# A change to a kernel

A Trainium2 kernel in raw Bass. Each change is traced through the code before it is run; then its result is given, and at the end why.

## The inputs

From the reference program:

~~~python
D_MODEL = 1024
BATCH = 1
SEQ = 512
DEPTH = 2
N_MIXERS = 2
N_GLA = (DEPTH + 1) // 2
N_POOL = DEPTH // 2
EPS = 1e-6
D_FF = 2816
GLA_HEADS = 4
GLA_KD = D_MODEL // 2
GLA_VD = D_MODEL
GLA_DK = GLA_KD // GLA_HEADS
GLA_DV = GLA_VD // GLA_HEADS
GATE_RANK = 16
GATE_TAU = 16.0
CHUNK = 64
POOL_WINDOWS = (2, 4, 8, 16)
POOL_GROUPS = len(POOL_WINDOWS)
POOL_GC = D_MODEL // POOL_GROUPS
MEM_LEN = 256
X_HEADS = 4
X_DH = D_MODEL // X_HEADS
kernel_name = "hybrid_gla_pool_macaron_memxattn"
_drawn_inputs = setup_inputs
def setup_inputs(seed: int = 0) -> dict:
    key = jax.random.key(seed)
    ks = iter(jax.random.split(key, 40))
    def nrm(shape, fan_in):
        return jax.random.normal(next(ks), shape, jnp.float32) * (fan_in ** -0.5)
    def gain(shape):
        return 1.0 + 0.02 * jax.random.normal(next(ks), shape, jnp.float32)
    def small(shape):
        return 0.01 * jax.random.normal(next(ks), shape, jnp.float32)
    D = D_MODEL
    return {
        "x": jax.random.normal(next(ks), (BATCH, SEQ, D), jnp.float32),
        "mem": jax.random.normal(next(ks), (BATCH, MEM_LEN, D), jnp.float32),
        "n_ffn1": gain((DEPTH, D)),
        "ffn1_w_gu": nrm((DEPTH, D, 2 * D_FF), D),
        "ffn1_w_down": nrm((DEPTH, D_FF, D), D_FF),
        "n_mix": gain((DEPTH, D)),
        "gla_w_in": nrm((N_GLA, D, 2 * GLA_KD + 2 * GLA_VD), D),
        "gla_w_g1": nrm((N_GLA, D, GATE_RANK), D),
        "gla_w_g2": nrm((N_GLA, GATE_RANK, GLA_KD), GATE_RANK),
        "gla_b_g": small((N_GLA, GLA_KD)),
        "gla_onorm": gain((N_GLA, GLA_DV)),
        "gla_w_out": nrm((N_GLA, GLA_VD, D), GLA_VD),
        "pool_w": nrm((N_POOL, POOL_GROUPS, POOL_GC, POOL_GC), POOL_GC),
        "pool_b": small((N_POOL, POOL_GROUPS, POOL_GC)),
        "pool_scale": gain((N_POOL, D)),
        "n_xattn": gain((DEPTH, D)),
        "n_mem": gain((DEPTH, D)),
        "x_w_q": nrm((DEPTH, D, D), D),
        "x_w_kv": nrm((DEPTH, D, 2 * D), D),
        "x_w_o": nrm((DEPTH, D, D), D),
        "n_ffn2": gain((DEPTH, D)),
        "ffn2_w_gu": nrm((DEPTH, D, 2 * D_FF), D),
        "ffn2_w_down": nrm((DEPTH, D_FF, D), D_FF),
        "n_final": gain((D,)),
    }
def setup_inputs(seed=0):
    import zlib
    import numpy as np
    out = dict(_drawn_inputs(seed))
    spreads = {}
    factors = {'n_ffn1': 4.032,
     'gla_b_g': 8.0,
     'gla_onorm': 5.109,
     'pool_b': 8.0,
     'pool_scale': 19.359,
     'n_xattn': 8.0,
     'n_mem': 8.0,
     'n_ffn2': 6.351,
     'n_final': 8.442}
    for name, (base, spread) in spreads.items():
        noise = np.random.default_rng([zlib.crc32(name.encode()), seed]).standard_normal(out[name].shape)
        drawn = base * np.exp(spread * noise) if base else spread * noise
        out[name] = __import__('jax').numpy.asarray(drawn.astype(out[name].dtype))
    for name, factor in factors.items():
        out[name] = (out[name] * factor).astype(out[name].dtype)
    return out
~~~

## The kernel

This version passes the check below. Parts that the changes do not touch are left out, as marked.

~~~python
from collections import namedtuple
from contextlib import ExitStack
import concourse.bass as bass
from concourse import mybir
F32 = mybir.dt.float32
F32R = mybir.dt.float32r
I32 = mybir.dt.int32
ALU = mybir.AluOpType
ACT = mybir.ActivationFunctionType
AX_X = mybir.AxisListType.X
P = 128
KB = 1024
def trunk(nc, io, out):
    _, SEQ, D = io.x.shape
    MEM = io.mem.shape[1]
    D_FF = io.ffn1_w_down.shape[1]
    T = SEQ // P
    C = D // P
    FC = D_FF // P
    HEADS = 4
# ... lines 21 to 25 left out
    DH = D // HEADS
    MT = MEM // P
# ... lines 28 to 34 stand in the diff
    HALF = FC // 2
    HALF_GROUPS = ((0, 6), (6, 5))
    KH, TH = C // 2, SEQ // 2
    PLAIN_FIRST = (4, 2, 2, 2)
    PRODUCTS = 7
    P1, P5, P6, P4, P2, P7, P3 = range(PRODUCTS)
# ... lines 41 to 46 left out
    DOWN_ORDER = (P1, P2, P5, P6, P3, P7, P4)
    DOWN_GROUPS = ((0, 4), (4, 4), (8, 3))
    DOWN_TILES = ((0, 2), (2, 2), (4, 2), (6, 2), (8, 2), (10, 1))
    PER = len(DOWN_TILES)
    LAST_TILE = PER * PRODUCTS
# ... lines 52 to 55 left out
    at, slot_end, slot_rows, area, loaded, mixed_slots, mixed_first = {}, [], [], [], [], [], {}
# ... lines 57 to 59 left out
    def place(name, parts, outs, rows=0, mixed=False, loads=1):
        at[name] = Place(len(slot_end), placed["parts"], placed["outs"])
# ... lines 62 to 72 left out
    def seven(n):
        return RUNS[n] == 1
# ... lines 75 to 79 left out
        for part in range(RUNS[n]):
# ... lines 81 to 100 left out
        for pair in range(4):
# ... lines 102 to 115 left out
        for pair in range(4):
# ... lines 117 to 130 left out
        for pair in range(4):
# ... lines 132 to 137 left out
        for pair in range(2):
# ... lines 139 to 152 left out
    def mixed_end(n, part):
        return mixed_first[n, part] + mixed_count(n, part)
# ... lines 155 to 163 left out
        return sum(not seven(i) for i in range(n))
    def tile(i, q):
        return PER * DOWN_ORDER.index(i) + q
# ... lines 167 to 170 left out
    def down_part(n):
        return PARTS if n == 3 else at["tile", n, 0].part
# ... lines 173 to 181 left out
    TRANSFERS = transfers_before(len(mixed_slots))
    H_BASE = {0: 0, 1: 8, 2: 16, 3: 24, 4: 32, 6: 40, 7: 48}
    ctx = ExitStack()
    with ctx:
        def sb(name, shape, dt=F32):
            return ctx.enter_context(nc.sbuf_tensor(name, shape, dt))
        def sem(name):
            return ctx.enter_context(nc.semaphore(name))
# ... lines 190 to 198 stand in the diff
        TURNED = (0, 2)
        o_scratch = nc.dram_tensor("o_scratch", [len(TURNED), T, DV, P], F32).ap()
# ... lines 201 to 205 left out
        raw = sb("raw", [P, 2, C, COLS])
        w_hi, w_lo = sb("w_hi", [P, 2, C, COLS], F32R), sb("w_lo", [P, 2, C, COLS], F32R)
        rms = sb("rms", [P, SEQ])
# ... lines 209 to 211 left out
        with nc.sbuf_tensor("acc_parts", [P, 2, SEQ], F32R) as acc_parts:
# ... lines 213 to 239 left out
        def region(name, offset, shape, dt=F32):
            with ExitStack() as e:
                if offset:
                    e.enter_context(nc.sbuf_tensor(f"below_{name}", [P, offset // 4], F32))
                return e.enter_context(nc.sbuf_tensor(name, shape, dt))
# ... lines 245 to 249 left out
        s_hi, s_lo = region("s_hi", 0, [P, 4, KH, TH], F32R), region("s_lo", 16 * KB, [P, 4, KH, TH], F32R)
# ... lines 251 to 254 left out
        half_hi, half_lo = region("half_hi", 44 * KB, [P, HALF, SEQ], F32R), region("half_lo", 66 * KB, [P, HALF, SEQ], F32R)
# ... lines 256 to 260 left out
        S = region("S", 52 * KB, [P, 2, DV])
# ... lines 262 to 294 left out
        def p_all_stored(n):
            by_act = sum(which in STORED_BY_ACT for which in BY_BLOCKS[:n + 1])
            if BY_BLOCKS[n] in STORED_BY_ACT:
# ... lines 298 to 304 stand in the diff
        def p_raw(h):
            return p_tok[:, h, :, :].rearrange("p t m -> p (t m)").rearrange("p (a s) -> p a s", a=MT)
        up = region("up", 0, [P, 4, PAD + SEQ])
# ... lines 308 to 313 left out
        band = region("band", 88 * KB, [P, 2, 2, BAND])
# ... lines 315 to 320 stand in the diff
        w_rest = region("w_rest", 32 * KB, [P, 3, SEQ])
        final_gain = region("final_gain", 38 * KB, [P, D])
        mid = region("mid", 44 * KB, [P, FC, SEQ])
        first_hi_forms = region("first_hi_forms", 88 * KB, [P, 4, TH], F32R)
        first_lo_forms = region("first_lo_forms", 92 * KB, [P, 4, TH], F32R)
# ... lines 326 to 328 left out
        ps = ctx.enter_context(nc.psum_tensor("ps", [P, 8, 512], F32))
# ... lines 330 to 350 left out
        sig = namedtuple("Semaphores", names)(*[sem(name) for name in names.split()])
        raw_loaded = [sem("raw_loaded_even"), sem("raw_loaded_odd")]
# ... lines 353 to 356 left out
        OPENED = 16
        T1_OPENED, T3_OPENED = 16 * len(rows), 112
        OUTER_LOADED = 16 * transfers_before(len(mixed_slots))
        FORM_SUMS = OPENED + 16 * len(FEEDS)
        TOKEN_SQUARES = ((0, 0), (0, 1), (1, 0), (1, 1), (1, 2), (1, 3), (0, 2), (0, 3))
        U4_SEEDED, C11_TAKEN, C22_READY, C12_TAKEN, C21_TAKEN, GATED = range(6)
# ... lines 363 to 370 stand in the diff
                return (sig.x_in_act if m % 2 else sig.x_in_dve), m // 2 + 1
            if f in AFTER_SEVEN:
# ... lines 373 to 427 left out
        def product_count(m, i):
            if i == P4 and first_of_run(m) or m == len(mixed_slots):
                return OPENED + PRODUCTS * m
# ... lines 431 to 444 stand in the diff
        RAW_AT = {(P1, 0): 0, (P1, 1): 1, (P2, 0): 2, (P2, 1): 3, (P3, 0): 4, (P3, 1): 5}
# ... lines 446 to 456 stand in the diff
            return x_scaled_odd if f in AFTER_SEVEN and kk % 2 else x_scaled
# ... lines 458 to 482 left out
        def down_form_source(n, k):
            i, q = DOWN_ORDER[k // PER], k % PER
            k0, nrows = DOWN_TILES[q]
            first = k0 + (HALF if i in (P2, P4, P3) else 0)
            return mid[:, first:first + nrows, row_tokens(n, i in (P4, P5, P6))]
# ... lines 488 to 506 left out
        def _(sp):
# ... lines 508 to 562 left out
            def load_ffn(n):
# ... lines 564 to 573 left out
                for part in range(RUNS[n]):
                    for s in run_slots(n, part):
# ... lines 576 to 578 left out
                        if w in mixed_slots and by_transfer(mixed_slots.index(w)):
# ... lines 580 to 582 left out
                              .then_inc(raw_loaded[w % 2], 16)
                            sp.dma_start(raw[:, w % 2, KH:, P:], both[:, KH:, 1, s * P:(s + 1) * P])\
                              .then_inc(raw_loaded[w % 2], 16)
                            continue
                        if s < 2 and n > 0 and seven(n - 1):
                            sp.wait_ge(sig.w_lo_ready, first_tile(n - 1) + tile(P7, 2 * s + 1) + 1)
                        else:
                            sp.wait_ge(sig.w_lo_ready, w - 1)
# ... lines 591 to 643 left out
        def _(pool):
# ... lines 645 to 677 left out
            def store_x(m):
                pool.wait_ge(sig.x_blocks_ready, m - 3)
                to = x_scratch.rearrange("(b i) f -> i b f", i=32)
                for a in range(4):
                    f0 = m * P + 32 * a
                    pool.dma_start(to[:, :, f0:f0 + 32],
# ... lines 684 to 690 stand in the diff
            def add_squares(f, ms=None):
                for m in ms or range(C):
                    pool.wait_ge(sig.sq_ready, C * (f - 1) + m + 1)
                    if m == 0:
                        if f > 1:
                            pool.wait_ge(sig.norm_summed, f - 1)
                        if f == 2:
                            pool.wait_ge(sig.at_lo_ready, HEADS)
                        nc.gpsimd.tensor_copy(acc[:], sq[:, 0, :]).then_inc(sig.sq_added, 1)
                    else:
                        pool.wait_ge(sig.sq_added, C * (f - 1) + m)
                        nc.gpsimd.tensor_tensor(acc[:], acc[:], sq[:, m % 2, :], ALU.add).then_inc(sig.sq_added, 1)
# ... lines 703 to 714 left out
            def turn_x():
                to = x_scratch.rearrange("(b i) f -> i b f", i=32)
                for m in range(C):
# ... lines 718 to 720 left out
                    for a in range(4):
                        f0 = m * P + 32 * a
                        pool.dma_start(to[:, :, f0:f0 + 32],
                                       x_blocks[32 * a:32 * (a + 1), m % 4, :].rearrange("i (b j) -> i b j", j=32))\
                            .then_inc((sig.x_stored_even, sig.x_stored_odd)[m // 2 % 2], 16)
                for l in range(C + 2, mixed_count(3, 0)):
# ... lines 727 to 734 stand in the diff
                            .then_inc(sig.x_turned, 16)
# ... lines 736 to 749 left out
            def memory_store():
                columns_of = mem_scratch.rearrange("(b i) t -> i b t", i=32)
                for mt in range(MT):
                    pool.wait_ge(sig.blocks_ready, mt + 1)
                    for a in range(4):
                        tokens_of = slice(mt * P + 32 * a, mt * P + 32 * (a + 1))
                        pool.dma_start(columns_of[:, :, tokens_of],
                                       mem_blocks[32 * a:32 * (a + 1), mt, :].rearrange("i (b j) -> i b j", j=32))\
                            .then_inc(sig.mem_stored, 16)
# ... lines 759 to 768 left out
            def add_run(n, part):
                for l in range(2, mixed_count(n, part)):
                    add_outer(n, part, l)
# ... lines 772 to 812 left out
# ... lines 813 to 823 stand in the diff
# ... lines 824 to 827 left out
            pool.dma_start(rms_scratch.rearrange("t p -> (t p)").unsqueeze(0), rms[0:1, :]).then_inc(sig.tok_loaded, 16)
# ... lines 829 to 834 stand in the diff
            pool.wait_ge(sig.mem_stored, MT * 4 * 16)
            pool.wait_ge(sig.qin_ready, HEADS)
            pool.wait_ge(sig.decay_ready, HEADS)
# ... lines 838 to 865 left out
        def _(pe):
# ... lines 867 to 925 left out
            def norm(f):
# ... lines 927 to 937 left out
                last.then_inc(sig.norm_summed, 1)
            def down_ready(n, k):
                i, last_slot = DOWN_ORDER[k // PER], mixed_end(n, 0) - 1
                pe.wait_ge(sig.form_lo_ready, FORMS_DONE[n] + k + 1)
# ... lines 942 to 947 stand in the diff
                        pe.wait_ge(sig.mixed_dve_step, dve_step(last_slot, C21_TAKEN))
                    if i in (P6, P3, P7):
                        pe.wait_ge(sig.evacuated, evacuated_after(n, {P6: P1, P3: P5, P7: P6}[i]))
# ... lines 951 to 954 left out
            def down_by_token():
                for k, js in [(k, range(2)) for k in range(BY_BLOCK)] + [(k, (j,)) for j in range(2)
                                                                         for k in range(BY_BLOCK, LAST_TILE)]:
# ... lines 958 to 964 stand in the diff
                        for n in range(nrows):
                            last = down_three(to, (left_hi[:, n, ts], left_lo[:, n, ts]), (hi[:, n, :], lo[:, n, :]),
                                              i in (P1, P2, P5, P4) and (q, n) == (0, 0), (q, n) == (PER - 1, nrows - 1))
                        last.then_inc(sig.part_done, 1)
            def down_by_column(n):
                for k in range(LAST_TILE):
# ... lines 971 to 977 stand in the diff
                        for r in range(nrows):
                            last = down_three(to, (hi[:, r, cs], lo[:, r, cs]), (right_hi[:, r, :], right_lo[:, r, :]),
# ... lines 980 to 1067 left out
            def mixed_slot(n, part, l, j=None):
# ... lines 1069 to 1080 left out
                if m > 0:
# ... lines 1082 to 1089 stand in the diff
                block_product(n, m, P6, b)
# ... lines 1091 to 1400 left out
        def _(act):
            def hi_part(out_ap, in_ap, **kw):
                return nc.scalar.activation(out_ap, in_ap, ACT.Copy, **kw)
# ... lines 1404 to 1426 left out
            def scale_x(f, kk):
                n = KH * FEEDS.index(f) + kk
                act.wait_ge(*x_final(f, kk))
                if f in AFTER_SEVEN:
                    act.wait_ge(sig.form_lo_ready, FORMS_DONE[AFTER_SEVEN[f]] + tile(P7, PER))
                    if kk >= 2:
                        act.wait_ge(sig.x_sum_step, OPENED + 4 * (n - kk) + 3 * (kk - 1))
                elif kk > 0:
                    act.wait_ge(sig.x_sum_step, OPENED + 4 * n)
                elif n > 0:
                    act.wait_ge(sig.form_lo_ready, form_count(mixed_first[n // KH, 0], P4))
                hi_part(x_scaled_of(f, kk)[:], x[:, kk, :], scale=gain(f, kk)).then_inc(sig.x_scaled_ready, 1)
# ... lines 1439 to 1540 left out
            def opening():
# ... lines 1542 to 1547 left out
                for c in range(2):
                    act.wait_ge(sig.evacuated, at["gu", 0, 0].out + c + 1)
# ... lines 1550 to 1558 stand in the diff
                x_sums_hi(0, 3)
                split_next(at["gu", 0, 2].slot)
            def ffn(n, between=None):
# ... lines 1562 to 1569 left out
                for part in range(RUNS[n]):
# ... lines 1571 to 1577 left out
                    for pair in range(C // 2):
                        split_next(at["down", n, part, pair, 0].slot)
                        w = at["down", n, part, pair, 1].slot
                        if part == 1:
                            feed(f, 2 * pair)
                            feed(f, 2 * pair + 1)
# ... lines 1584 to 1593 stand in the diff
                i, q = DOWN_ORDER[k // PER], k % PER
                g, last_slot = q // 2, mixed_end(n, 0) - 1
# ... lines 1596 to 1612 left out
            def down_form_hi(n, k):
# ... lines 1614 to 1618 left out
                elif i in (P5, P4):
                    act.wait_ge(sig.mixed_dve_step, dve_step(last_slot, GATED))
# ... lines 1621 to 1633 stand in the diff
# ... lines 1634 to 1637 left out
# ... lines 1638 to 1648 stand in the diff
# ... lines 1649 to 1661 left out
            def feed_after_products(n):
# ... lines 1663 to 1666 left out
# ... lines 1667 to 1682 stand in the diff
# ... lines 1683 to 1697 left out
# ... lines 1698 to 1704 stand in the diff
# ... lines 1705 to 1716 left out
            def sums_hi(f):
                if f == SUM_FEEDS[0]:
                    hi_part(mean_r[:], mean_d[:])
                act.wait_ge(sig.sq_added, C * f)
                hi_part(acc_hi, acc[:]).then_inc(sig.acc_hi_ready, 1)
            def norm_roots(f):
                if f in SUM_FEEDS:
                    sums_hi(f)
                norm_root(f)
# ... lines 1726 to 1818 left out
            def memory_scale():
                act.wait_ge(sig.mem_loaded, 16)
                for mt in range(MT):
                    nc.scalar.activation(mem_blocks[:, mt, :], mem_tok[:, mt, :], ACT.Square,
                                         scale=float(D) ** -0.5, accum_out=mem_rms[:, mt:mt + 1])\
                      .then_inc(sig.mem_squared, 1)
                act.wait_ge(sig.mem_squared, MT)
                nc.scalar.activation(mem_rms[:], mem_rms[:], ACT.Sqrt, bias=eps[:]).then_inc(sig.mem_root, 1)
                act.wait_ge(sig.mem_rms_ready, 1)
                for mt in range(MT):
                    nc.scalar.activation(mem_tok[:, mt, :], mem_tok[:, mt, :], ACT.Copy,
                                         scale=mem_rms[:, mt:mt + 1]).then_inc(sig.mem_scaled, 1)
# ... lines 1831 to 1853 left out
            def band_split():
# ... lines 1855 to 1857 left out
# ... lines 1858 to 1864 stand in the diff
# ... lines 1865 to 1965 left out
            def gates_split():
                act.wait_ge(gates_loaded, 112)
                hi_part(g1_hi, g1[:].unsqueeze(2).broadcast_to([P, C, 3, RANK])).then_inc(sig.g_hi_ready, 1)
                hi_part(g2_all[:], g2[:]).then_inc(sig.g_hi_ready, 1)
# ... lines 1970 to 1994 left out
            scale_x(0, 0)
# ... lines 1996 to 2002 stand in the diff
# ... lines 2003 to 2093 left out
        def _(dve):
            def lo_part(out_ap, value, hi):
                return nc.vector.tensor_tensor(out_ap, value, hi.bitcast(F32), ALU.subtract)
# ... lines 2097 to 2159 left out
            def sum_x_first(f, kk):
                done = OPENED + 4 * KH * FEEDS.index(f) + 3 * kk
                low, high, sums, scaled = slice(0, TH), slice(TH, SEQ), x_sums_early[:, kk], x_scaled_of(f, kk)
                dve.wait_ge(sig.x_scaled_ready, OPENED + KH * FEEDS.index(f) + kk + 1)
                nc.vector.scalar_tensor_tensor(sums[:, 0, :], x[:, kk + KH, high], gain(f, kk + KH), scaled[:, high],
                                               ALU.mult, ALU.subtract).then_inc(sig.x_sum_step, 1)
                nc.vector.tensor_tensor(sums[:, 2, :], scaled[:, low], scaled[:, high], ALU.subtract)\
                  .then_inc(sig.x_sum_step, 1)
                dve.wait_ge(sig.x_sum_step, done + 1)
                nc.vector.scalar_tensor_tensor(sums[:, 1, :], sums[:, 0, :], -1.0, scaled[:, low],
                                               ALU.mult, ALU.subtract).then_inc(sig.x_sum_step, 1)
# ... lines 2171 to 2281 left out
                    nc.vector.tensor_tensor(t[:, s % 2, :], ps[:, at["gu", n, s].out % 4, :], rms[:], ALU.mult)\
# ... lines 2283 to 2378 left out
            def opening():
# ... lines 2380 to 2384 left out
                for c in range(2):
                    dve.wait_ge(sig.part_done, p0 + c + 1)
                    nc.vector.tensor_tensor(t[:, c, :], ps[:, (o0 + c) % 4, :], rms[:], ALU.mult)\
                      .then_inc(sig.evacuated, 1)
                sum_x(0, 1)
# ... lines 2390 to 2402 stand in the diff
                sum_columns(0)
# ... lines 2404 to 2407 left out
            def ffn(n, between=None):
# ... lines 2409 to 2416 left out
                for part in range(RUNS[n]):
# ... lines 2418 to 2420 left out
                    def residual(m):
# ... lines 2422 to 2427 left out
                        if part == 1:
# ... lines 2429 to 2436 stand in the diff
                    if seven(n):
                        down_products(n)
                        continue
                    for pair in range(C // 2):
# ... lines 2441 to 2446 left out
                        for m in (2 * pair, 2 * pair + 1):
                            residual(m)
                            if part == 1:
# ... lines 2450 to 2460 stand in the diff
                            band_split()
            def part(name, c):
                dve.wait_ge(sig.part_done, at[name].part + c + 1)
# ... lines 2464 to 2469 left out
            def sums_lo(f):
                dve.wait_ge(sig.acc_hi_ready, SUM_FEEDS.index(f) + 1)
                lo_part(acc_lo, acc[:], acc_hi).then_inc(sig.acc_lo_ready, 1)
            def norm_inverses(f):
                if f in SUM_FEEDS:
                    sums_lo(f)
                norm_inverse(f)
# ... lines 2477 to 2494 left out
            def spread_rms(f):
                dve.wait_ge(sig.rms_spread, SPREAD_FEEDS.index(f) + 1)
                nc.vector.tensor_copy(rms[:], ps[:, 4, :]).then_inc(sig.norm_ready, 1)
                dve.wait_ge(sig.norm_ready, RMS_FEEDS.index(f) + 1)
# ... lines 2499 to 2505 stand in the diff
                lo_part(down_w(n, w_lo, k), down_source(n, k), down_w(n, w_hi, k)).then_inc(sig.w_lo_ready, 1)
            def down_form_lo(n, k):
                i, q = DOWN_ORDER[k // PER], k % PER
                row_sums, before = ROW_SUMS[n]
# ... lines 2510 to 2516 stand in the diff
                ks, first, second = slice(k0, k0 + nrows), row_tokens(n, False), row_tokens(n, True)
                dve.wait_ge(sig.form_lo_ready, FORMS_DONE[n] + tile(P5, q) + 1)
                nc.vector.tensor_tensor(mid[:, ks, second], mid[:, ks, second], mid[:, ks, first], ALU.subtract)\
                  .then_inc(ROW_SUMS[n][0], 1)
# ... lines 2521 to 2577 left out
            def down_products(n):
                if n == 3:
                    nc.vector.tensor_scalar_mul(rms_neg[:], rms_tok[:], -0.5).then_inc(sig.tok_ready, 1)
                    dve.wait_ge(sig.tok_ready, len(TOK_FEEDS) + 1)
# ... lines 2582 to 2588 stand in the diff
                        down_lo(n, k)
# ... lines 2590 to 2596 left out
                        third_form(n, k - tile(P3, 1))
# ... lines 2598 to 2604 stand in the diff
                        early_gained(0)
# ... lines 2606 to 2617 left out
            def feed_after_products(n):
# ... lines 2619 to 2635 stand in the diff
                    sum_x_last(f, kk)
# ... lines 2637 to 2640 left out
                sum_four(first)
# ... lines 2642 to 2649 stand in the diff
                nc.vector.tensor_tensor(acc[:], acc[:], square_of(f, m), ALU.add).then_inc(sig.sq_added, 1)
# ... lines 2651 to 2719 left out
            def entering_q(h):
# ... lines 2721 to 2723 left out
# ... lines 2724 to 2729 stand in the diff
                        dve.wait_ge(sig.s_lo_ready, 3 * h + max(n - 1, 0))
# ... lines 2731 to 2768 left out
            def o_turned(h):
                dve.wait_ge(sig.evacuated, at[f"c{h}"].out + 2)
# ... lines 2771 to 2777 stand in the diff
                    bank = 6 + c if h == 1 else None if h in TURNED else part(f"t{h}", c)
# ... lines 2779 to 2797 left out
            def memory_scale():
                dve.wait_ge(sig.mem_root, 1)
                nc.vector.reciprocal(mem_rms[:], mem_rms[:]).then_inc(sig.mem_rms_ready, 1)
            def memory_blocks():
                for mt in range(MT):
                    dve.wait_ge(sig.mem_scaled, mt + 1)
                    nc.vector.transpose(mem_blocks[:, mt, :], mem_tok[:, mt, :]).then_inc(sig.blocks_ready, 1)
# ... lines 2805 to 2960 left out
            def pooled_lo(g):
# ... lines 2962 to 2964 left out
                lo_part(p_lo[:, gs, :], means[g][:, :, PAD:], p_hi[:, gs, :]).then_inc(sig.p_lo_ready, 1)
            def band_split():
# ... lines 2967 to 2973 stand in the diff
# ... lines 2974 to 3014 left out
            lo_part(w_lo[:, 1, C // 2:, :], raw[:, 1, C // 2:, :], w_hi[:, 1, C // 2:, :]).then_inc(sig.w_lo_ready, 1)
            nc.vector.tensor_copy(x[:, C - 2, :], ps[:, IN_BANK[C - 2], :]).then_inc(sig.x_in_dve, 1)
            dve.wait_ge(sig.x_in_act, 4)
# ... lines 3018 to 3025 stand in the diff
            dve.wait_ge(sig.gt_hi_ready, 1)
            lo_part(gt_all[GR:2 * GR, :], gt[GR:2 * GR, :], gt_all[GR:2 * GR, :]).then_inc(sig.gt_lo_ready, 1)
# ... lines 3028 to 3147 left out
def kernel(**inputs):
# ... lines 3149 to 3153 left out
    for name, value in inputs.items():
        array = np.ascontiguousarray(value)
        arrays[f"in_{name}"] = array
        io[name] = nc.dram_tensor(f"in_{name}", array.shape, mybir.dt.from_np(array.dtype), kind="ExternalInput").ap()
# ... lines 3158 to 3162 left out
~~~

## The check

Each version is built for the chip and then run in the instruction-level simulator with its race detector on. The run must end, and the outputs must be finite and agree with the reference within bounds. A version can fail by a data race, a semaphore race, a deadlock, NaN or inf, wrong values, a read of memory that it has not written, or a refusal by the build. The simulator fills memory that was never written with NaN and refuses most reads of bytes that still belong to an earlier tile. The race detector takes semaphore waits and drains, with what follows from them, as order. Queue order serves between TensorE's matmuls and transposes, except in the row-tile case below; on another engine it does not order a compute instruction's write after an earlier compute instruction's read, whatever the distance. It also counts as data races, when nothing orders them, two engines on one PSUM bank and 32-partition quadrant, reads included; two matmuls from different row tiles of one tiling mode into one bank and quadrant; and two Pool instructions in which different Q7 cores both read or both write the same 16 partitions, the cores being counted from each operand's start partition. A wait on an engine's compute instruction covers its earlier compute instructions. Most reads of SBUF or PSUM bytes last written under another tensor's name are refused, padding included.

## Change 1, to the kernel above

~~~diff
--- before.py
+++ after.py
@@ -28,7 +28,7 @@
     EPS = 1e-6
     WINDOWS = (2, 4, 8, 16)
     PAD = WINDOWS[-1]
-    RUNS = (2, 1, 2, 1)
+    RUNS = (1, 1, 2, 1)
     COLS = 256
     assert (SEQ, D, DK, DV, MT, FC) == (512, 1024, P, 2 * P, 2, 22)
     FEEDS = (0, 3, 4, 7)
@@ -190,9 +190,8 @@
         x = sb("x", [P, C, SEQ])
         with ExitStack() as early:
             xg_blocks = early.enter_context(nc.sbuf_tensor("xg_blocks", [P, C // 2, SEQ], F32))
-            mem_tok = early.enter_context(nc.sbuf_tensor("mem_tok", [P, MT, D], F32))
+            early.enter_context(nc.sbuf_tensor("between_blocks", [P, MT, D], F32))
             x_turned = early.enter_context(nc.sbuf_tensor("x_turned", [P, T, SEQ], F32))
-            mem_blocks = early.enter_context(nc.sbuf_tensor("mem_blocks", [P, MT, D], F32))
         with ExitStack() as last_run:
             w_chain = last_run.enter_context(nc.sbuf_tensor("w_chain", [P, HALF, SEQ], F32))
         h_hi, h_lo = sb("h_hi", [P, C, SEQ], F32R), sb("h_lo", [P, C, SEQ], F32R)
@@ -298,7 +297,7 @@
                 return sig.p_stored_by_act, 64 * by_act
             return sig.p_stored, 64 * (len(TURNED) + n + 1 - by_act)
         def p_all_loaded(n):
-            return (sig.p_loaded_even, sig.p_loaded_odd)[n % 2], 32 * (n // 2 + 1) + 16 * (n >= HEADS)
+            return (sig.p_loaded_even, sig.p_loaded_odd)[n % 2], 32 * (n // 2 + 1) + 16 * (1 + (n >= HEADS))
         p_blocks = sq[:].rearrange("p a n -> p (a n)")
         def p_columns(n):
             return p_scratch[n].rearrange("t (b i) s -> i (t b) s", i=32)
@@ -315,6 +314,7 @@
         first_hi = region("first_hi", 90 * KB + 512, [P, 2, SEQ], F32R)
         later_hi = region("later_hi", 94 * KB + 512, [P, 2, BAND], F32R)
         first_lo = region("first_lo", 95 * KB + 768, [P, 2, PAD], F32R)
+        mem_tok, mem_blocks = region("mem_tok", 44 * KB, [P, MT, D]), region("mem_blocks", 52 * KB, [P, MT, D])
         x_scaled_odd = region("x_scaled_odd", 48 * KB, [P, SEQ])
         x_sums_early = region("x_sums_early", 50 * KB, [P, KH, 4, TH])
         x_blocks = region("x_blocks", 88 * KB, [P, 4, SEQ])
@@ -363,8 +363,8 @@
         SEEDED, P5_TAKEN, LOW_SILU = 1, 2, 3
         block = ctx.enter_context(nc.Block())
         FEED_AFTER = (1, 4, 5)
-        X_COUNTED = (1, 5, 6)
-        AFTER_SEVEN = {4: 1}
+        X_COUNTED = (5, 6)
+        AFTER_SEVEN = {1: 0, 4: 1}
         X_OUT = {2: ("OUT", 1, 0), 3: ("xo", 0, 0), 7: ("xo", 1, 0)}
         def x_final(f, m):
             if f == 0:
@@ -431,14 +431,17 @@
             return OPENED + PRODUCTS * m + i + int(first_of_run(m) and i < P4)
         FORMS_DONE = {n: form_count(mixed_end(n, 0), P4) for n in range(4) if seven(n)}
         PRODUCTS_DONE = {n: OPENED + PRODUCTS * mixed_end(n, 0) for n in FORMS_DONE}
-        CHAIN_ADDED = {1: ((sig.mem_stored, 64 * MT), (sig.tok_loaded, 32), (sig.gain_loaded, 0)),
-                       3: ((sig.t1_added, T1_OPENED + 16 * TRANSFERS), (sig.p_loaded_even, 112), (sig.p_loaded_odd, 112))}
-        T3_ADDED = {1: ((sig.o_loaded, 64), (sig.p_loaded_even, 64), (sig.p_loaded_odd, 64)),
-                    3: ((sig.t3_added, T3_OPENED + 16 * TRANSFERS), (sig.o_loaded, 80), (sig.x_turned, 80))}
-        REST_LOADED = {1: (sig.gt_lo_ready, 1), 3: (sig.x_sums_ready, OPENED + KH * len(FEEDS))}
-        CHAIN_LOADED = {1: ((sig.gate_neg, 2), (sig.gate_log, 2), (sig.gate_ln, 2)),
+        CHAIN_ADDED = {0: ((sig.x_stored_even, 0), (sig.x_stored_odd, 0), (sig.x_turned, 0)),
+                       1: ((sig.mem_stored, 64 * MT), (sig.tok_loaded, 32), (sig.gain_loaded, 0)),
+                       3: ((sig.t1_added, T1_OPENED + 16 * TRANSFERS), (sig.p_loaded_even, 128), (sig.p_loaded_odd, 128))}
+        T3_ADDED = {0: ((sig.o_loaded, 0), (sig.p_loaded_even, 0), (sig.p_loaded_odd, 0)),
+                    1: ((sig.o_loaded, 80), (sig.p_loaded_even, 80), (sig.p_loaded_odd, 80)),
+                    3: ((sig.t3_added, T3_OPENED + 16 * TRANSFERS), (sig.o_loaded, 96), (sig.x_turned, 48 + 80))}
+        REST_LOADED = {0: (sig.mask_ready, 1), 1: (sig.gt_lo_ready, 1), 3: (sig.x_sums_ready, OPENED + KH * len(FEEDS))}
+        CHAIN_LOADED = {0: ((sig.x_in_dve, 4), (sig.identity_ready, 1), (sig.consts_ready, 4)),
+                        1: ((sig.gate_neg, 2), (sig.gate_log, 2), (sig.gate_ln, 2)),
                         3: ((sig.x_in_act, 4), (sig.first_w_hi, PIECES), (sig.t1_loaded, OPENED + 16 * TRANSFERS))}
-        ROW_SUMS = {1: (sig.z_biased, HEADS), 3: (sig.x_sum_step, FORM_SUMS)}
+        ROW_SUMS = {0: (sig.first_cols_done, 1), 1: (sig.z_biased, HEADS), 3: (sig.x_sum_step, FORM_SUMS)}
         def down_bank(n, i, j):
             first = 0 if n == 3 else down_out(n, 0) % 4
             return {P1: 4, P6: 4, P7: 4, P2: 6, P5: first, P3: first, P4: 2 - first}[i] + j
@@ -446,11 +449,13 @@
         def down_w(n, parts, k):
             spot = (2 * down_area(n) + k) % 4
             return wide(parts[:, spot // 2])[:, 2 * (spot % 2):2 * (spot % 2) + DOWN_TILES[k % PER][1], :]
-        def down_forms(first, parts, k):
-            nrows, at_k = DOWN_TILES[k % PER][1], 2 * ((k - 2) % 2)
-            if k < 2:
+        def extra_forms(n):
+            return 2 if n > 0 else 0
+        def down_forms(n, first, parts, k):
+            nrows, at_k = DOWN_TILES[k % PER][1], 2 * (k % 2)
+            if k < extra_forms(n):
                 return first[:, 2 * k:2 * k + nrows, :]
-            return parts[:, (k - 2) % 8 // 2, at_k:at_k + nrows, :]
+            return parts[:, (k - extra_forms(n)) % 8 // 2, at_k:at_k + nrows, :]
         def square_of(f, m):
             return (t if f in AFTER_SEVEN and m % 4 >= 2 else sq)[:, m % 2, :]
         def x_scaled_of(f, kk):
@@ -684,7 +689,7 @@
                                    xg_blocks[32 * a:32 * (a + 1), m - 4, :].rearrange("i (b j) -> i b j", j=32))\
                         .then_inc((sig.x_stored_even, sig.x_stored_odd)[m // 2 % 2], 16)
             def load_x_turned(g, done):
-                pool.wait_ge((sig.x_stored_even, sig.x_stored_odd)[g], 2 * 4 * 16)
+                pool.wait_ge((sig.x_stored_even, sig.x_stored_odd)[g], 48 + 2 * 4 * 16)
                 fs, of = (slice((2 * n + g) * 2 * P, (2 * n + g + 1) * 2 * P) for n in (0, 1))
                 pool.dma_start(x_turned[:, :, fs], x_scratch.rearrange("(t p) f -> p t f", p=P)[:, :, of])\
                     .then_inc(done, 16)
@@ -727,8 +732,8 @@
                     add_outer(3, 0, l)
                     if l in X_BACK:
                         half, pair = divmod(X_BACK.index(l), 2)
-                        pool.wait_ge(sig.x_stored_even, (C + 4) * 2 * 16)
-                        pool.wait_ge(sig.x_stored_odd, (C + 4) * 2 * 16)
+                        pool.wait_ge(sig.x_stored_even, 48 + (C + 4) * 2 * 16)
+                        pool.wait_ge(sig.x_stored_odd, 48 + (C + 4) * 2 * 16)
                         hs, tokens_of = slice(half * SEQ, (half + 1) * SEQ), slice(2 * pair, 2 * pair + 2)
                         pool.dma_start(x_by_token[:, tokens_of, hs],
                                        x_scratch.rearrange("(t p) f -> p t f", p=P)[:, tokens_of, hs])\
@@ -813,11 +818,9 @@
             for part in range(6):
                 pool.dma_start(g2[part * RANK:(part + 1) * RANK, :], io.gla_w_g2[0]).then_inc(gates_loaded, 16)
             add_run(0, 0)
-            add_run(0, 1)
-            pool.wait_ge(sig.product_done, OPENED + PRODUCTS * mixed_end(0, 1))
+            add_down_sums(0)
+            pool.wait_ge(sig.form_lo_ready, FORMS_DONE[0] + tile(P7, PER))
             pool.dma_start(mem_tok[:], io.mem[0].rearrange("(t p) d -> p t d", p=P)).then_inc(sig.mem_loaded, 16)
-            memory_store()
-            add_squares(1)
             pool.wait_ge(sig.norm_summed, 1)
             nc.gpsimd.memset(scan_mask[:], 1.0).then_inc(sig.scanmask_ready, 1)
             pool.wait_ge(sig.scanmask_ready, 1)
@@ -829,6 +832,7 @@
             pool.wait_ge(sig.tok_loaded, 16)
             pool.dma_start(rms_tok[:], rms_scratch.rearrange("t p -> p t"), allow_slow_non_contiguous=True)\
                 .then_inc(sig.tok_loaded, 16)
+            memory_store()
             store_o(0)
             load_o(0)
             store_o(2)
@@ -942,6 +946,8 @@
                 pe.wait_ge(sig.w_lo_ready, first_tile(n) + k + 1)
                 if k % PER == 0:
                     if i == P2:
+                        if n == 0:
+                            pe.wait_ge(sig.cols_ready, 2)
                         pe.wait_ge(sig.mixed_dve_step, dve_step(last_slot, C11_TAKEN))
                         pe.wait_ge(sig.mixed_act_step, act_step(last_slot, P5_TAKEN))
                     if i in (P5, P4):
@@ -958,7 +964,7 @@
                     i, q = DOWN_ORDER[k // PER], k % PER
                     down_ready(3, k)
                     hi, lo = down_w(3, w_hi, k), down_w(3, w_lo, k)
-                    left_hi, left_lo = down_forms(first_hi_forms, s_hi, k), down_forms(first_lo_forms, s_lo, k)
+                    left_hi, left_lo = down_forms(3, first_hi_forms, s_hi, k), down_forms(3, first_lo_forms, s_lo, k)
                     nrows = DOWN_TILES[q][1]
                     for j in js:
                         to, ts = ps[:, down_bank(3, i, j), :], slice(j * P, (j + 1) * P)
@@ -971,7 +977,7 @@
                     i, q = DOWN_ORDER[k // PER], k % PER
                     down_ready(n, k)
                     hi, lo = down_w(n, w_hi, k), down_w(n, w_lo, k)
-                    right_hi, right_lo = down_forms(first_hi_forms, s_hi, k), down_forms(first_lo_forms, s_lo, k)
+                    right_hi, right_lo = down_forms(n, first_hi_forms, s_hi, k), down_forms(n, first_lo_forms, s_lo, k)
                     nrows = DOWN_TILES[q][1]
                     for c in range(C // 2):
                         to, cs = ps[:, down_bank(n, i, c // 2), c % 2 * TH:(c % 2 + 1) * TH], slice(c * P, (c + 1) * P)
@@ -1082,8 +1088,6 @@
                     pe.wait_ge(sig.mixed_act_step, count(3, act_step(m - 1, P5_TAKEN)))
                 if (part, l) == (0, 0):
                     pe.wait_ge(sig.x_sums_ready, OPENED + KH * (n + 1))
-                if (n, part, l) == (0, 1, 0):
-                    pe.wait_ge(sig.cols_ready, 2)
                 block_product(n, m, P5, 7)
                 form_ready(P6)
                 pe.wait_ge(sig.mixed_act_step, count(3, act_step(m, SEEDED)))
@@ -1550,9 +1554,6 @@
                     nc.scalar.activation(t[:, c, :], t[:, c, :], ACT.Silu).then_inc(sig.silu_done, 1)
                 x_sums_hi(0, 1)
                 scale_x(0, 2)
-                for c in range(2):
-                    act.wait_ge(sig.evacuated, at["gu", 0, 1].out + c + 1)
-                    hi_part(half_hi[:, c, :], t[:, c, :]).then_inc(sig.mid_hi_ready, 1)
                 split_next(at["gu", 0, 1].slot)
                 x_sums_hi(0, 2)
                 scale_x(0, 3)
@@ -1584,10 +1585,6 @@
                             split_next(w)
                         elif pair < 3:
                             split_next(w)
-                        if (n, part, pair) == (0, 0, 1):
-                            gates_split()
-                        if (n, part, pair) == (0, 1, 0):
-                            memory_scale()
                         if (n, part, pair) == (2, 1, 1):
                             band_split()
             def down_hi(n, k):
@@ -1621,13 +1618,14 @@
                     act.wait_ge(row_sums, before + HALF)
                 else:
                     act.wait_ge(row_sums, before + HALF + PER * (P6, P3, P7).index(i) + q + 1)
-                if k < 2 and n == 3:
-                    act.wait_ge(sig.x_turned, 16 + 64)
-                elif 2 <= k < 10:
-                    act.wait_ge(sig.product_done, product_count(last_slot, (P5, P6, P7, P3)[(k - 2) // 2]))
-                elif k >= 10:
-                    act.wait_ge(sig.part_done, down_part(n) + 2 * (k - 7))
-                hi_part(down_forms(first_hi_forms, s_hi, k), down_form_source(n, k)).then_inc(sig.form_hi_ready, 1)
+                in_ring = k - extra_forms(n)
+                if in_ring < 0 and n == 3:
+                    act.wait_ge(sig.x_turned, 48 + 16 + 64)
+                elif 0 <= in_ring < 8:
+                    act.wait_ge(sig.product_done, product_count(last_slot, (P5, P6, P7, P3)[in_ring // 2]))
+                elif in_ring >= 8:
+                    act.wait_ge(sig.part_done, down_part(n) + 2 * (k - 7 + 2 - extra_forms(n)))
+                hi_part(down_forms(n, first_hi_forms, s_hi, k), down_form_source(n, k)).then_inc(sig.form_hi_ready, 1)
             def down_products(n):
                 down_hi(n, 3)
                 for k in range(LAST_TILE):
@@ -1638,11 +1636,14 @@
                     if k + 4 < LAST_TILE:
                         down_form_hi(n, k + 4)
                     if n < 3:
+                        if k == 4 and n == 0:
+                            gates_split()
                         if k == 12:
                             nc.scalar.activation(idle[:], eps[:], ACT.Sqrt)
                         if k == LAST_TILE - 2:
-                            scale_x(FEED_AFTER[n], 0)
-                            scale_x(FEED_AFTER[n], 1)
+                            if n == 1:
+                                scale_x(FEED_AFTER[n], 0)
+                                scale_x(FEED_AFTER[n], 1)
                             feed_square(FEED_AFTER[n], 0)
                         continue
                     if k == 18:
@@ -1667,16 +1668,24 @@
                 for m in range(KH):
                     act.wait_ge(*x_final(f, m))
                     feed_hi(f, m)
-                scale_x(f, 2)
+                if n == 1:
+                    scale_x(f, 2)
                 split_hi(w % 2, area[w], loaded[w], slot_end[w - 3], C)
-                scale_x(f, 3)
+                if n == 1:
+                    scale_x(f, 3)
                 for m in range(KH, C):
                     act.wait_ge(*x_final(f, m))
                     feed_hi(f, m)
                 for m in range(KH, C):
                     feed_square(f, m)
+                if n == 0:
+                    sums_hi(f)
                 split_hi((w + 1) % 2, area[w + 1], loaded[w + 1], slot_end[w - 1], C)
+                if n == 0:
+                    memory_scale()
                 norm_root(f)
+                if n == 0:
+                    return
                 for kk in range(KH):
                     x_sums_hi(f, kk)
             def token_out(tt):
@@ -1698,7 +1707,8 @@
             def feed_square(f, m):
                 act.wait_ge(*x_final(f, m))
                 if f in AFTER_SEVEN:
-                    act.wait_ge(sig.sq_added, C * (f - 1) + max(m - 3, 0))
+                    if C * (f - 1) + m > 3:
+                        act.wait_ge(sig.sq_added, C * (f - 1) + max(m - 3, 0))
                 elif C * (f - 1) + m >= 2:
                     act.wait_ge(sig.sq_added, C * (f - 1) + m - 1)
                 nc.scalar.activation(square_of(f, m), x[:, m, :], ACT.Square).then_inc(sig.sq_ready, 1)
@@ -1858,7 +1868,7 @@
                 hi_part(first_hi[:, :, BAND:], band[:, :, 0, BAND - 1:BAND].broadcast_to([P, 2, SEQ - BAND]))\
                     .then_inc(sig.band_hi_ready, 1)
             def tokens(g):
-                act.wait_ge((sig.x_turned, sig.gain_loaded)[g], 16 + 48 * g)
+                act.wait_ge((sig.x_turned, sig.gain_loaded)[g], 48 + 16)
                 act.wait_ge(sig.tok_ready, TOK_FEEDS.index(5) + 1)
                 for tt in range(T):
                     hi_part(xt_hi[:, g, tt, :], x_turned[:, tt, g * 2 * P:(g + 1) * 2 * P], scale=rms_tok[:, tt:tt + 1])\
@@ -1996,7 +2006,6 @@
             first_square(1)
             first_square(2)
             ffn(0)
-            norm_roots(1)
             split_next(at["Q0"].slot)
             act.wait_ge(sig.gt_ready, 1)
             hi_part(gt_all[:], gt[:]).then_inc(sig.gt_hi_ready, 1)
@@ -2390,13 +2399,13 @@
                 for c in range(2):
                     dve.wait_ge(sig.part_done, p0 + c + 3)
                     dve.wait_ge(sig.silu_done, c + 1)
-                    nc.vector.tensor_tensor(t[:, c, :], t[:, c, :], ps[:, (o0 + 2 + c) % 4, :], ALU.mult)\
+                    nc.vector.tensor_tensor(mid[:, c, :], t[:, c, :], ps[:, (o0 + 2 + c) % 4, :], ALU.mult)\
                       .then_inc(sig.evacuated, 1)
                 x_sums_lo(0, 1)
                 sum_x(0, 2)
                 for c in range(2):
-                    dve.wait_ge(sig.mid_hi_ready, c + 1)
-                    lo_part(half_lo[:, c, :], t[:, c, :], half_hi[:, c, :]).then_inc(sig.mid_ready, 1)
+                    dve.wait_ge(sig.evacuated, o0 + 2 + c + 1)
+                    nc.vector.tensor_tensor(mid[:, c, :], mid[:, c, :], rms[:], ALU.mult).then_inc(sig.mid_ready, 1)
                 split_next(at["gu", 0, 1].slot)
                 x_sums_lo(0, 2)
                 sum_x(0, 3)
@@ -2429,8 +2438,6 @@
                             dve.wait_ge(sig.x_half_ready, OPENED + C * split_runs_before(n) + m + 1)
                         nc.vector.tensor_tensor(x[:, m, :], x[:, m, :], t[:, c, :], ALU.add)\
                           .then_inc(sig.x_ready if part == 1 else sig.x_half_ready, 1)
-                        if (n, part, m) == (0, 1, C // 2):
-                            dve.wait_ge(sig.mem_stored, MT * 4 * 16)
                         if (n, part) == (2, 1) and m >= 4:
                             dve.wait_ge(*x_final(5, m))
                             nc.vector.transpose(xg_blocks[:, m - 4, :], x[:, m, :]).then_inc(sig.x_blocks_ready, 1)
@@ -2450,11 +2457,6 @@
                                 feed(f, m)
                         if part == 1 or pair < 3:
                             split_next(w)
-                        if (n, part, pair) == (0, 0, 1):
-                            all_columns()
-                        if (n, part, pair) == (0, 1, 0):
-                            memory_scale()
-                            memory_blocks()
                         if (n, part, pair) == (2, 0, 1):
                             window_counts()
                         if (n, part, pair) == (2, 1, 1):
@@ -2499,7 +2501,7 @@
             def turn_block(m):
                 dve.wait_ge(*x_final(7, m))
                 if m >= 4:
-                    dve.wait_ge((sig.x_stored_even, sig.x_stored_odd)[m // 2 % 2], 2 * 2 * 4 * 16)
+                    dve.wait_ge((sig.x_stored_even, sig.x_stored_odd)[m // 2 % 2], 48 + 2 * 2 * 4 * 16)
                 nc.vector.transpose(x_blocks[:, m % 4, :], x[:, m, :]).then_inc(sig.x_blocks_ready, 1)
             def down_lo(n, k):
                 dve.wait_ge(sig.w_hi_ready, first_tile(n) + k + 1)
@@ -2510,7 +2512,7 @@
                 dve.wait_ge(sig.form_hi_ready, FORMS_DONE[n] + k + 1)
                 if i in (P5, P6, P3, P7):
                     dve.wait_ge(row_sums, before + HALF + (0 if i == P5 else PER * (P6, P3, P7).index(i) + q + 1))
-                lo_part(down_forms(first_lo_forms, s_lo, k), down_form_source(n, k), down_forms(first_hi_forms, s_hi, k))\
+                lo_part(down_forms(n, first_lo_forms, s_lo, k), down_form_source(n, k), down_forms(n, first_hi_forms, s_hi, k))\
                     .then_inc(sig.form_lo_ready, 1)
             def second_form(n, q):
                 k0, nrows = DOWN_TILES[q]
@@ -2582,7 +2584,7 @@
                     nc.vector.tensor_scalar_mul(rms_tok[:], rms_tok[:], 0.5).then_inc(sig.tok_ready, 1)
                 down_lo(n, 3)
                 if n == 3:
-                    dve.wait_ge(sig.x_turned, 16 + 64)
+                    dve.wait_ge(sig.x_turned, 48 + 16 + 64)
                     dve.wait_ge(sig.tok_ready, len(TOK_FEEDS) + 2)
                 for k in range(LAST_TILE):
                     if k >= 4:
@@ -2598,7 +2600,9 @@
                     if k % PER == 3 and k > PER:
                         take_product(n, DOWN_ORDER[k // PER - 1])
                     if n < 3:
-                        if k >= LAST_TILE - 2:
+                        if k == 4 and n == 0:
+                            all_columns()
+                        if k >= LAST_TILE - 2 and n == 1:
                             sum_x_first(FEED_AFTER[n], k - (LAST_TILE - 2))
                         continue
                     if k == 19:
@@ -2619,17 +2623,25 @@
                 f, w = FEED_AFTER[n], first_tile(n) + LAST_TILE
                 for m in range(KH):
                     feed(f, m)
-                sum_x_first(f, 2)
+                if n == 1:
+                    sum_x_first(f, 2)
                 add_square(f, 1)
                 add_square(f, 2)
                 split_lo(w % 2, area[w], w + 1, C)
                 take_product(n, P4)
-                sum_x_first(f, 3)
+                if n == 1:
+                    sum_x_first(f, 3)
                 for m in range(KH, C):
                     feed(f, m)
                 for m in range(3, C):
                     add_square(f, m)
+                if n == 0:
+                    sums_lo(f)
                 split_lo((w + 1) % 2, area[w + 1], w + 2, C)
+                if n == 0:
+                    memory_scale()
+                    norm_inverse(f)
+                    return
                 first = mixed_slots.index(w + 2)
                 sum_columns(first)
                 for kk in range(KH):
@@ -2642,8 +2654,9 @@
             def add_square(f, m):
                 dve.wait_ge(sig.sq_ready, C * (f - 1) + m + 1)
                 if m == 1:
-                    dve.wait_ge(sig.norm_summed, f - 1)
-                    dve.wait_ge(sig.sq_added, C * (f - 1))
+                    if f > 1:
+                        dve.wait_ge(sig.norm_summed, f - 1)
+                        dve.wait_ge(sig.sq_added, C * (f - 1))
                     nc.vector.tensor_tensor(acc[:], square_of(f, 0), square_of(f, 1), ALU.add).then_inc(sig.sq_added, 2)
                     return
                 dve.wait_ge(sig.sq_added, C * (f - 1) + m)
@@ -2724,6 +2737,8 @@
                 lo_part(qin_lo[:], e[:, 1, :], qin_hi[:]).then_inc(sig.qin_lo_ready, 1)
             def states(h):
                 dve.wait_ge(sig.decay_ready, h + 1)
+                if h == 0:
+                    dve.wait_ge(sig.mem_stored, MT * 4 * 16)
                 for n in range(T - 1):
                     update = ps[:, 6 + n // 2, (n % 2) * DV:(n % 2 + 1) * DV]
                     if n >= 2 or (h > 0 and n == 0):
@@ -2771,7 +2786,7 @@
                 nc.vector.transpose(p_blocks, o_tok[:].rearrange("p t d -> p (t d)")).then_inc(sig.o_blocks_ready, 1)
             def gated(h):
                 if h in TURNED:
-                    dve.wait_ge(sig.o_loaded, 32 * (TURNED.index(h) + 1))
+                    dve.wait_ge(sig.o_loaded, 16 + 32 * (TURNED.index(h) + 1))
                 else:
                     dve.wait_ge(sig.part_done, at[f"t{h}"].part + 2)
                 for c in range(2):
@@ -2967,7 +2982,7 @@
                 dve.wait_ge(sig.band_hi_ready, 2)
                 lo_part(first_lo[:], band[:, :, 0, 0:PAD], first_hi[:, :, 0:PAD]).then_inc(sig.band_lo_ready, 1)
             def tokens(g):
-                dve.wait_ge((sig.x_turned, sig.gain_loaded)[g], 16 + 48 * g)
+                dve.wait_ge((sig.x_turned, sig.gain_loaded)[g], 48 + 16)
                 for tt in range(T):
                     dve.wait_ge(sig.xt_hi_ready, T * g + tt + 1)
                     scaled_lo_part(xt_lo[:, g, tt, :], x_turned[:, tt, g * 2 * P:(g + 1) * 2 * P],
@@ -3018,8 +3033,8 @@
             dve.wait_ge(sig.x_in_dve, 4)
             sum_x(0, 0)
             ffn(0)
-            norm_inverses(1)
             query_key("Q0", q, float(DK) ** -0.5)
+            memory_blocks()
             dve.wait_ge(sig.g1_done, 1)
             nc.vector.tensor_tensor(gt[:], ps[0:3 * GR, 6, :], rms[0:3 * GR, :], ALU.mult).then_inc(sig.gt_ready, 1)
             dve.wait_ge(sig.gt_ready, 1)
~~~

### Trace

1. Hunks in diff order.
- `RUNS = (1, 1, 2, 1)`: FFN 0 becomes a `seven` run.
- `mem_tok`, `mem_blocks` leave `early` (a filler keeps the offsets) and become regions at 44 KB and 52 KB.
- `p_all_loaded`, `CHAIN_ADDED`, `T3_ADDED`, `REST_LOADED`, `CHAIN_LOADED`, `ROW_SUMS`, `X_COUNTED`, `AFTER_SEVEN`: entries for n = 0, shifted bases.
- `extra_forms`, `down_forms`: no extra form slots for n = 0.
- `load_x_turned`, `X_BACK`, `turn_block`, `tokens`, `gated`: waits raised by 48 or 16.
- Pool: `add_down_sums(0)`, later `mem_tok` load, later `memory_store()`, no `add_squares(1)`.
- PE: `cols_ready` wait moves to P2 of n = 0.
- ACT and DVE: the opening writes `mid`; `gates_split`, `all_columns`, `memory_scale`, `memory_blocks`, norm 1 move; ring waits change; `states(0)` waits on `mem_stored`.

2. Is any loader governed by `seven` and left unchanged? `load_ffn(n)` on SP holds `if s < 2 and n > 0 and seven(n - 1):` with `sig.w_lo_ready, first_tile(n - 1) + tile(P7, 2 * s + 1) + 1`, and otherwise `sig.w_lo_ready, w - 1`. Before, the first branch held only for n = 2. Now `seven(0)` is true, so n = 1 takes it too. Step 8 returns to the values.

3. Space and lifetime of the moved memory tensors. `mid` is 22 x 512 x 4 = 45056 bytes, 44 KB to 88 KB. `mem_tok` takes 44 to 52 KB, `mem_blocks` 52 to 60 KB, inside rows 0 to 7 of `mid`. Pool loads after `FORMS_DONE[0] + tile(P7, PER)` = +36 forms. Forms 36 to 41 are P4, whose `first` adds `HALF`, so they read from 66 KB up. The load cannot meet them. `S` at 52 KB is covered by the new `dve.wait_ge(sig.mem_stored, MT * 4 * 16)` in `states(0)`. Other regions of those bytes are in lines left out.

4. Chain semaphores. `tokens(1)` waited for 16 + 48 on `gain_loaded`, so a chain adds 48 to each of its three semaphores. `x_stored_even`, `x_stored_odd` and `x_turned` now gain 48, and the waits in `load_x_turned`, `X_BACK`, `turn_block` and `tokens(0)` gain 48. `o_loaded` for n = 3 goes 80 to 96 and p goes 112 to 128, one more 16 each. The printed sums agree.

5. Form ring for n = 0. `in_ring = k`; k = 0 to 7 wait for P5, P6, P7, P3 of the last mixed slot. At k = 8 the wait is `down_part + 2 * 3`, three tiles, where reuse of form 0 needs only one. At k = 20 it is 2 * 15, tiles 0 to 14. Could this stricter wait close a cycle? ACT issues form k at trip k - 4 and needs tile k - 6, whose weights ACT split at earlier trips. The printed evacuations are also early enough: P1 is taken at DVE trip 9 for PE tile 18, P5 at 21 for 24, P6 at 27 for 30. No cycle appears; at k = 41 the wait is for tile 35.

6. Norm 1. `add_square` adds 2 at m = 1 and 1 for m = 2 to 7, giving 8, which `sums_hi(1)` awaits as `C * f`. ACT writes squares 0 to 3 to four places (`sq`, `sq`, `t`, `t`); m = 4 waits for `sq_added` 1, met only after the first add, which reads squares 0 and 1. m = 7 waits for 4, past square 3. Those reuses are ordered.

7. The opening. DVE writes `mid[:, c, :]` (44 to 48 KB) and then waits `evacuated, o0 + 2 + c + 1` before scaling in place; its increments run o0 + 1 to o0 + 4, so the read follows the write. The same wait covers the read of `t` before a later overwrite by DVE. `memory_scale` is paired: ACT raises `mem_root`, DVE raises `mem_rms_ready`, neither behind the other's later work. `memory_store` waits for `blocks_ready`, raised after `query_key("Q0")`, ahead of the new wait in `states(0)`. The printed order is acyclic.

8. Back to SP. `first_tile(n) + k + 1` on `w_lo_ready` and `w = first_tile(n) + LAST_TILE` show that tiles and slots share one numbering. Slot w loads `raw[:, w % 2]`, last used by slot w - 2 unless that slot is a tile. Counting from 1, `w_lo_ready >= w - 1` says slot w - 2 has been split, so the buffer is free. That is the `else` line.

For n = 1, s = 0 the new wait is `first_tile(0) + tile(P7, 1) + 1` = first_tile(0) + 32; for s = 1 it is first_tile(0) + 34. The last tile of n = 0 alone brings the count to first_tile(0) + 42. Both waits are met before FFN 0 is finished.

9. Is n = 1 directly behind n = 0, as the branch supposes? `FEEDS = (0, 3, 4, 7)` are the FFN feeds and `FEED_AFTER = (1, 4, 5)`. n = 1 feeds on 3, n = 2 on 4. After n = 1 comes feed 4, FFN 2 at once, so the short wait fits there. After n = 0 comes feed 1, the GLA, with `split_next(at["Q0"].slot)`, then feed 2 with `("xo", 0, 0)` as the output before feed 3. Many slots lie between first_tile(0) + 42 and n = 1's first w. The old wait here was w - 1, far larger.

10. Can anything else order it? SP's previous load, of slot w - 1, by the same rule waits at most for slot w - 3, leaving slot w - 2 unsplit. SP can then issue the DMA into `raw[:, w % 2]` while ACT or DVE still reads slot w - 2, as in `lo_part(..., raw..., w_hi...)`, or while slot w - 2's own DMA is landing. The Trainium skill's DMA page says that two DMAs on one queue are not ordered and that a completion semaphore is the only order. Lines 564 to 573 and 576 to 578 are left out and might hold a wait; the printed branch itself supplies none.

11. Weighing. The ring, chain counts and memory lifetimes close on printed lines. The `load_ffn(1)` loads of s = 0 and 1 lose the wait that freed `raw`, and the race detector needs only the missing order. The early +16 on `raw_loaded[w % 2]` could also confuse counts, but it belongs to the same DMA and the overwrite comes first. The forecast is a data race on `raw`.

Verdict before the run: it fails with a data race (chance of passing: 14 in 100).

### Result

The version failed with a data race.

~~~text
RaceCondition: Single-core race (core 0)
WRITE(raw) without proper synchronization with prior op WRITE(raw) that updates raw_loaded_even to 672, but this WRITE only waited on raw_loaded_even >= 656. Both are SDMA packets (numbered per (queue, engine) ring, over the whole run, in the order their producers registered them): prior is packets on HWDGE queue of SP (qSPDynamicHW) engines 0,1,2,3,4,5,6,7,8,9,10,11,12,13,14,15 (#130 on engine 0); current is packets on HWDGE queue of SP (qSPDynamicHW) engines 0,1,2,3,4,5,6,7,8,9,10,11,12,13,14,15 (#132 on engine 0): same ring (engine 0), but no packet from #130 up to (not including) #132 carr [cut]
Prior Instruction I-313 :  SP DMACopy wait:S[w_lo_ready]>=97 out=[dt.float32@raw_set:[[4096, 128], [256, 8], [1, 256]]] in=[dt.float32@in_x_w_o_set+512:[[1024, 128], [131072, 8], [1, 256]]] queue=qSPDynamicHW mode=Copy oob_is_err=True cce_op=AluOpType.bypass single_packet=False ant_dge_precooked=True  update:S[raw_loaded_even]+=16
Current Instruction I-317 :  SP DMACopy wait:S[w_lo_ready]>=54 out=[dt.float32@raw_set:[[4096, 128], [256, 8], [1, 128]]] in=[dt.float32@in_ffn2_w_gu_set:[[5632, 128], [720896, 8], [1, 128]]] queue=qSPDynamicHW mode=Copy oob_is_err=True cce_op=AluOpType.bypass single_packet=False ant_dge_precooked=True  update:S[raw_loaded_even]+=16
~~~

## Trying a fix

Steps 2 and 8 to 10 found this fault. I-313 is slot 98, waiting 97; I-317 loads slot 100 for `ffn2_w_gu`, waiting 54 = first_tile(0) + 32, where `w - 1` gives 99. Restricting the branch to n = 2 restores that wait. The message is cut after "carr".

~~~diff
--- before.py
+++ after.py
@@ -590,5 +590,5 @@
                               .then_inc(raw_loaded[w % 2], 16)
                             continue
-                        if s < 2 and n > 0 and seven(n - 1):
+                        if s < 2 and n > 1 and seven(n - 1):
                             sp.wait_ge(sig.w_lo_ready, first_tile(n - 1) + tile(P7, 2 * s + 1) + 1)
                         else:
~~~

For n = 1 the first two loads wait for `w - 1` again, so slot w - 2 has landed and been split before its half of `raw` is overwritten. For n = 2 the short wait stays, and n = 3 follows a run that is not seven. The wait adds no cycle, since the kernel used it here before. The remaining risk is a shifted count in FFN 1 to FFN 3 that the first stop hid; the printed sums agree, so passing is likelier. Chance of passing: 76 in 100.

The patched version passed the check.

The run confirms that the restored `w - 1` wait ends the race on `raw` and that no other fault in the later runs stops the check; it was not run on a chip. The patch cures the fault. It leaves the rest of the change in place, and n = 2 keeps its short wait.

## Why change 1 failed

The rule is in the code: slot w loads into `raw[:, w % 2]`, so what was last loaded there must be split first. For n = 1 that is slot w - 2, which `sp.wait_ge(sig.w_lo_ready, w - 1)` secures. The short wait is written for a run directly after a seven-product run. In the first kernel `seven(0)` was false, so n = 1 took the `else` line.

A chip could be harmed too (not run): the short wait does not cover the split of slot w - 2, and the Trainium skill's DMA page says that one queue does not hold a later DMA behind an earlier one's write, so `raw` can be overwritten before that split.

The trace in hindsight. The forecast was right, and by the real cause. Step 8 decided it with the short wait for n = 1, and step 10 named the reported pair: a new DMA "while slot w - 2's own DMA is landing". The recounts that decide hold: 32, 34 and 42 in steps 8 and 9. Step 3 is wrong that the other regions of those bytes are in lines left out: `half_hi` at 44 KB, `x_scaled_odd` at 48 KB and `x_sums_early` at 50 KB are printed. Step 10's doubt about lines 564 to 573 and 576 to 578 is settled: nothing there ordered the load. Step 11's count confusion on `raw_loaded` shares this cause, and the patched version lacks it.

To carry over. When a change makes a phase satisfy a predicate such as `seven(n - 1)`, evaluate each untouched test of that predicate for the new phase, and check that a shortened buffer-reuse wait still covers the slot last loaded into that buffer when other phases lie between.
